# A change to a kernel

A Trainium2 kernel in Tile for eight cores. Each change is traced through the code before it is run; then its result is given, and at the end why.

## The reference

~~~python
import math
import jax, jax.numpy as jnp
from jax import lax
import numpy as np
D_MODEL = 1024
BATCH = 1
SEQ = 1024
DEPTH = 1
CHUNK = 64
N_META = 16
N_HEADS = 8
HEAD_DIM = 64
V_HEAD_DIM = 2 * HEAD_DIM
ATT_QK = N_HEADS * 2 * HEAD_DIM
ATT_V = N_HEADS * V_HEAD_DIM
CONV_CH = D_MODEL
CONV_K = 31
D_FF = 2816
FFN_CONV_K = 3
QB = 128
NEG_INF = -1e30
IN_COLS = 2 * ATT_QK + ATT_V + 2 * CONV_CH + 2 * D_MODEL
kernel_name = "hybrid_diffattn_conformer_conv_stream_block"
def _rms(x, w, eps=1e-6):
    xf = x.astype(jnp.float32)
    y = xf * lax.rsqrt(jnp.mean(xf * xf, axis=-1, keepdims=True) + eps)
    return (y * w.astype(jnp.float32)).astype(x.dtype)
def _layernorm(x, w, b, eps=1e-5):
    xf = x.astype(jnp.float32)
    mu = jnp.mean(xf, axis=-1, keepdims=True)
    xc = xf - mu
    y = xc * lax.rsqrt(jnp.mean(xc * xc, axis=-1, keepdims=True) + eps)
    return (y * w.astype(jnp.float32) + b.astype(jnp.float32)).astype(x.dtype)
def _causal_dwconv(x, w, b):
    k, c = w.shape
    y = lax.conv_general_dilated(
        x, w[:, None, :].astype(x.dtype), window_strides=(1,), padding=[(k - 1, 0)],
        dimension_numbers=('NWC', 'WIO', 'NWC'), feature_group_count=c)
    return y + b.astype(x.dtype)
def _diff_attention(q, k, v, lam, cid):
    b, lp = q.shape[0], q.shape[1]
    nblk = lp // QB
    qf = q.astype(jnp.float32) * (HEAD_DIM ** -0.5)
    kf = k.astype(jnp.float32)
    vf = v.astype(jnp.float32)
    def block(i):
        start = i * QB
        qb = lax.dynamic_slice_in_dim(qf, start, QB, axis=1)
        qc = lax.dynamic_slice_in_dim(cid, start, QB, axis=0)
        s = jnp.einsum('bqhmd,bkhmd->bhmqk', qb, kf)
        mask = cid[None, :] <= qc[:, None]
        p = jax.nn.softmax(jnp.where(mask, s, NEG_INF), axis=-1)
        a = p[:, :, 0] - lam * p[:, :, 1]
        return jnp.einsum('bhqk,bkhe->bqhe', a, vf)
    o = lax.map(block, jnp.arange(nblk))
    return jnp.moveaxis(o, 0, 1).reshape(b, lp, N_HEADS, V_HEAD_DIM)
def setup_float32(seed: int = 0) -> dict:
    key = jax.random.key(0)
    ks = jax.random.split(key, 24)
    f32 = jnp.float32
    nrm = lambda k, shape, scale: (jax.random.normal(k, shape, f32) * scale)
    gain = lambda k, shape: 1.0 + 0.05 * jax.random.normal(k, shape, f32)
    L = DEPTH
    return {
        "x": nrm(ks[0], (BATCH, SEQ, D_MODEL), 1.0),
        "meta_tokens": nrm(ks[1], (N_META, D_MODEL), 0.5),
        "norm_mix_w": gain(ks[2], (L, D_MODEL)),
        "w_in": nrm(ks[3], (L, D_MODEL, IN_COLS), D_MODEL ** -0.5),
        "lambda_q1": nrm(ks[4], (L, HEAD_DIM), 0.1),
        "lambda_k1": nrm(ks[5], (L, HEAD_DIM), 0.1),
        "lambda_q2": nrm(ks[6], (L, HEAD_DIM), 0.1),
        "lambda_k2": nrm(ks[7], (L, HEAD_DIM), 0.1),
        "subln_w": gain(ks[8], (L, V_HEAD_DIM)),
        "conv_dw_w": nrm(ks[9], (L, CONV_K, CONV_CH), CONV_K ** -0.5),
        "conv_dw_b": nrm(ks[10], (L, CONV_CH), 0.02),
        "conv_ln_w": gain(ks[11], (L, CONV_CH)),
        "conv_ln_b": nrm(ks[12], (L, CONV_CH), 0.02),
        "w_conv_out": nrm(ks[13], (L, CONV_CH, D_MODEL), CONV_CH ** -0.5),
        "w_out": nrm(ks[14], (L, D_MODEL, D_MODEL), D_MODEL ** -0.5),
        "norm_ffn_w": gain(ks[15], (L, D_MODEL)),
        "w_up": nrm(ks[16], (L, D_MODEL, 2 * D_FF), D_MODEL ** -0.5),
        "ffn_dw_w": nrm(ks[17], (L, FFN_CONV_K, 2 * D_FF), FFN_CONV_K ** -0.5),
        "ffn_dw_b": nrm(ks[18], (L, 2 * D_FF), 0.02),
        "w_down": nrm(ks[19], (L, D_FF, D_MODEL), D_FF ** -0.5),
        "norm_final_w": gain(ks[20], (D_MODEL,)),
    }
def reference_float32(x, meta_tokens, norm_mix_w, w_in, lambda_q1, lambda_k1, lambda_q2, lambda_k2,
              subln_w, conv_dw_w, conv_dw_b, conv_ln_w, conv_ln_b, w_conv_out, w_out,
              norm_ffn_w, w_up, ffn_dw_w, ffn_dw_b, w_down, norm_final_w):
    b, s, d = x.shape
    total = s + N_META
    lp = ((total + QB - 1) // QB) * QB
    meta = jnp.broadcast_to(meta_tokens[None].astype(x.dtype), (b, N_META, d))
    h = jnp.concatenate([meta, x], axis=1)
    h = jnp.pad(h, ((0, 0), (0, lp - total), (0, 0)))
    pos = jnp.arange(lp)
    cid = jnp.where(pos < N_META, 0, (pos - N_META) // CHUNK + 1)
    splits = [ATT_QK, 2 * ATT_QK, 2 * ATT_QK + ATT_V,
              2 * ATT_QK + ATT_V + 2 * CONV_CH, 2 * ATT_QK + ATT_V + 2 * CONV_CH + D_MODEL]
    for l in range(DEPTH):
        lambda_init = 0.8 - 0.6 * math.exp(-0.3 * l)
        n = _rms(h, norm_mix_w[l])
        z = n @ w_in[l]
        q, k, v, glu, g_att, g_conv = jnp.split(z, splits, axis=-1)
        lam = (jnp.exp(jnp.sum(lambda_q1[l].astype(jnp.float32) * lambda_k1[l].astype(jnp.float32)))
               - jnp.exp(jnp.sum(lambda_q2[l].astype(jnp.float32) * lambda_k2[l].astype(jnp.float32)))
               + lambda_init)
        q = q.reshape(b, lp, N_HEADS, 2, HEAD_DIM)
        k = k.reshape(b, lp, N_HEADS, 2, HEAD_DIM)
        v = v.reshape(b, lp, N_HEADS, V_HEAD_DIM)
        o = _diff_attention(q, k, v, lam, cid)
        y_att = (_rms(o, subln_w[l]) * (1.0 - lambda_init)).reshape(b, lp, ATT_V).astype(h.dtype)
        u = glu[..., :CONV_CH] * jax.nn.sigmoid(glu[..., CONV_CH:])
        u = _causal_dwconv(u, conv_dw_w[l], conv_dw_b[l])
        u = jax.nn.silu(_layernorm(u, conv_ln_w[l], conv_ln_b[l]))
        y_conv = u @ w_conv_out[l]
        m = jax.nn.sigmoid(g_att) * y_att + jax.nn.sigmoid(g_conv) * y_conv
        h = h + m @ w_out[l]
        n2 = _rms(h, norm_ffn_w[l])
        up = _causal_dwconv(n2 @ w_up[l], ffn_dw_w[l], ffn_dw_b[l])
        gate, val = jnp.split(up, 2, axis=-1)
        h = h + (jax.nn.silu(gate) * val) @ w_down[l]
    out = _rms(h, norm_final_w)
    return out[:, N_META:N_META + s]
_drawn_inputs = setup_float32
def setup_float32(seed=0):
    import zlib
    import numpy as np
    out = dict(_drawn_inputs(seed))
    spreads = {}
    factors = {'lambda_k1': 4.194,
     'lambda_q2': 4.465,
     'conv_dw_b': 4.839,
     'conv_ln_w': 2.966,
     'conv_ln_b': 8.0,
     'ffn_dw_b': 4.263,
     'subln_w': 3.628,
     'norm_ffn_w': 2.941}
    for name, (base, spread) in spreads.items():
        noise = np.random.default_rng([zlib.crc32(name.encode()), seed]).standard_normal(out[name].shape)
        drawn = base * np.exp(spread * noise) if base else spread * noise
        out[name] = __import__('jax').numpy.asarray(drawn.astype(out[name].dtype))
    for name, factor in factors.items():
        out[name] = (out[name] * factor).astype(out[name].dtype)
    return out
def setup_inputs():
    return {k: jnp.asarray(v).astype(jnp.bfloat16) for k, v in setup_float32(0).items()}
def reference(**inputs):
    out = reference_float32(**{k: v.astype(jnp.float32) for k, v in inputs.items()})
    return jax.tree.map(lambda v: v.astype(jnp.bfloat16), out)
~~~

## The kernel

This version passes the check below. Parts that the changes do not touch are left out, as marked.

~~~python
import concourse.bass as bass
import concourse.tile as tile
from concourse import mybir
from concourse.libnrt import PhysicalAddress, get_dma_mask_from_physical, logical_to_physical_core_id
from concourse.masks import make_identity
BF = mybir.dt.bfloat16
F32 = mybir.dt.float32
ACT = mybir.ActivationFunctionType
ALU = mybir.AluOpType
AX = mybir.AxisListType
GROUPS = [list(range(8))]
NP = 1040
CHUNKS = [(0, 400), (400, 784), (784, 1040)]
SEC = {"q": 0, "k": 1, "v": 2, "ga": 3, "gb": 4, "gatt": 5, "gconv": 6}
def input_shard_spec():
    ax = ("core_a", "core_b", "hbm")
    return {
        "conv_dw_w": (None, None, ax),
        "conv_dw_b": (None, ax),
    }
def kernel(tc, ins, outs):
    nc = tc.nc
    V, S, G, T, SY = nc.vector, nc.scalar, nc.gpsimd, nc.tensor, nc.sync
# ... lines 24 to 27 left out
    with ExitStack() as es:
        arena = es.enter_context(tc.tile_pool(name="arena", bufs=1))
        const = es.enter_context(tc.tile_pool(name="const", bufs=1))
        work = es.enter_context(tc.tile_pool(name="work", bufs=1))
        small = es.enter_context(tc.tile_pool(name="small", bufs=6))
        att_es = ExitStack()
        dram = es.enter_context(tc.tile_pool(name="dram", bufs=1, space=bass.MemoryType.DRAM))
        rot = att_es.enter_context(tc.tile_pool(name="rot", bufs=2))
        att = att_es.enter_context(tc.tile_pool(name="att", bufs=1))
        psum_es = ExitStack()
        pb = psum_es.enter_context(tc.tile_pool(name="pb", bufs=2, space=bass.MemoryType.PSUM))
        pa_ = psum_es.enter_context(tc.tile_pool(name="pa_", bufs=2, space=bass.MemoryType.PSUM))
        po_ = psum_es.enter_context(tc.tile_pool(name="po_", bufs=1, space=bass.MemoryType.PSUM))
        pf_ = psum_es.enter_context(tc.tile_pool(name="pf_", bufs=1, space=bass.MemoryType.PSUM))
        def psa(shape, dt, name):
            return pa_.tile(shape, dt, name=name, tag="a")
        def pso(shape, dt, name):
            return po_.tile(shape, dt, name=name, tag="o")
        def psf(shape, dt, name):
            return pf_.tile(shape, dt, name=name, tag="f")
        w_co = arena.tile([128, 8, 1024], BF, name="w_co", offset=0)
        w_o = arena.tile([128, 8, 1024], BF, name="w_o", offset=16384)
        nTh = [arena.tile([128, 8, 4, 128], BF, name=f"nT{h}", offset=90112 + 8192 * h) for h in range(2)]
        nTm = arena.tile([128, 8, 16], BF, name="nTm", offset=106496)
        wi = {}
        for n, s in SEC.items():
            wi[n] = arena.tile([128, 8, 128], BF, name=f"wi_{n}", offset=106752 + 2048 * s)
        XOFF = 32768
        U4OFF = 121088
        ident = const.tile([128, 128], BF, name="ident")
        make_identity(nc, ident[:])
        ones_inv = const.tile([128, 128], BF, name="ones_inv")
        V.memset(ones_inv[:], 1.0 / 1024)
        identf = const.tile([128, 128], F32, name="identf")
        V.tensor_copy(identf[:], ident[:])
        onesf = const.tile([128, 128], F32, name="onesf")
        V.memset(onesf[:], 1.0)
        onesb = const.tile([128, 128], BF, name="onesb")
        V.memset(onesb[:], 1.0)
        eps6 = const.tile([128, 1], F32, name="eps6")
        V.memset(eps6[:], 1e-6)
        warm = const.tile([128, 1], F32, name="warm")
        S.activation(warm[:], eps6[:], ACT.Sqrt)
        mhalf = const.tile([128, 1], F32, name="mhalf")
        V.memset(mhalf[:], -0.5)
        def rpow(o, i, eps):
            n = o.shape[0]
            G.tensor_single_scalar(o, i, eps, ALU.add)
            G.tensor_tensor(o, o, mhalf[:n], ALU.pow)
        xl = work.tile([128, 1024], BF, name="xl", tag="xl")
        xm = arena.tile([16, 1024], BF, name="xm", offset=49152)
        vecm = const.tile([8, 128], BF, name="vecm")
        vec1 = const.tile([128, 128], BF, name="vec1")
        vec2 = const.tile([128, 128], BF, name="vec2")
        def rows(name, n):
            a = ins[name]
            a = a[0] if len(a.shape) == 2 else a
            return a.rearrange("(r c) -> r c", c=128)
        def load_wi(n):
            src = ins["w_in"][0].rearrange("(k p) c -> p k c", p=128)
            return SY.dma_start(wi[n][:], src[:, :, bass.ds(pid * 128 + SEC[n] * 1024, 128)])
# ... lines 89 to 95 left out
        cw = const.tile([8, 4, 128], BF, name="cw")
# ... lines 97 to 99 left out
        VC1 = const.tile([128, 128], F32, name="VC1")
        VC2 = const.tile([128, 88], F32, name="VC2")
        upad = arena.tile([128, 1072], BF, name="upad", offset=129664)
        S1 = work.tile([128, 8, 2, 130], BF, name="S1")
        S2 = work.tile([128, 8, 130], BF, name="S2")
        kT = att.tile([128, NP], BF, name="kT")
        qT = att.tile([128, NP], BF, name="qT")
        sa = att.tile([128, NP], BF, name="sa")
        vx = att.tile([128, 9, 128], BF, name="vx")
# ... lines 109 to 111 left out
        xT = work.tile([128, 8, 130], BF, name="xT")
        ssc = const.tile([128, 4], F32, name="ssc")
        mine = [arena.tile([128, 4, 128], BF, name=f"mine{h}", offset=XOFF + 1024 * h) for h in range(2)]
        wmix = const.tile([128, 8], F32, name="wmix")
        wb = lambda a, b, n: wmix[:, a:b].unsqueeze(2).to_broadcast([128, b - a, n])
        sqj = rot.tile([128, 1024], BF, name="sqj", tag="at")
# ... lines 118 to 122 left out
        sqj = rot.tile([128, 1024], BF, name="sqj", tag="at")
# ... lines 124 to 130 left out
        ptl = pb.tile([128, 8, 128], BF, name="ptl", tag="s")
# ... lines 132 to 134 left out
        xn = rot.tile([128, 1024], BF, name="xn")
        pt = pb.tile([128, 8, 128], BF, name="pt", tag="s")
# ... lines 137 to 143 left out
        xnm = rot.tile([128, 1024], BF, name="xn")
# ... lines 145 to 160 left out
        def after_bcast(d):
            tc.add_manual_dep(d.ins, gate_in.ins.name,
                              mybir.DependencyInfo(mybir.DependencyClass.Sync, mybir.DependencyReason.DATA),
                              reason="after the gather has started")
# ... lines 165 to 168 left out
        lam4 = const.tile([128, 4, 64], BF, name="lam4")
# ... lines 170 to 176 left out
        subb = const.tile([128, 128], BF, name="subb")
# ... lines 178 to 183 left out
        hh = dram.tile([16, 1024], BF, name="hh")
        SY.dma_start(hh[0:2, :], ins["meta_tokens"][14:16, :])
        SY.dma_start(hh[2:16, :].rearrange("(s t) d -> s t d", t=2),
                    x[0].rearrange("(s t) d -> s t d", t=128)[0:7, 126:128, :])
        def pj(n, c, p, ks=range(8)):
            for k in ks:
                T.matmul(p.rearrange("p (n f) -> p n f", f=128), wi[n][:, k, :], nTh[k // 4][:, 4 * c:4 * c + 4, k % 4, :],
                         start=(k == 0), stop=(k == 7), skip_group_check=True)
        def pjm(n, p):
            for k in range(8):
                T.matmul(p, wi[n][:, k, :], nTm[:, k, :], start=(k == 0), stop=(k == 7), skip_group_check=True)
        th = rot.tile([128, 1024], BF, name="th", tag="xn")
        half = lambda c: slice(512 * c, 512 * c + 512)
        pg = {n: pb.tile([128, 1024], F32, name=f"pj_{n}", tag="s") for n in ("gb", "ga")}
# ... lines 198 to 204 left out
        thm = small.tile([128, 16], BF, name="thm")
# ... lines 206 to 217 left out
        U4 = arena.tile([128, 4, 1068], BF, name="U4", offset=U4OFF)
# ... lines 219 to 221 left out
        xh = work.tile([2, 1024], BF, name="xh")
        SY.dma_start(xh[:], hh[bass.ds(pid * 2, 2), :])
        maskq = const.tile([128, 128], BF, name="maskq")
        maskk = const.tile([128, 64], BF, name="maskk")
# ... lines 226 to 239 left out
        lnh = const.tile([128, 16], F32, name="lnh")
        V.tensor_single_scalar(lnh[:], VC1[:, 8:24], 0.5, ALU.mult)
        subw = const.tile([128, 128], F32, name="subw")
# ... lines 243 to 247 left out
        lp = const.tile([128, 2, 64], F32, name="lp")
        V.tensor_tensor(lp[:], lam4[:, 0::2, :], lam4[:, 1::2, :], ALU.mult)
        ls = const.tile([128, 2], F32, name="ls")
        V.tensor_reduce(ls[:], lp[:], AX.X, ALU.add)
        le = const.tile([128, 2], F32, name="le")
        S.activation(le[:], ls[:], ACT.Exp)
        nlam = const.tile([128, 1], F32, name="nlam")
        V.tensor_scalar(nlam[:], le[:, 1:2], le[:, 0:1], -0.2, ALU.subtract, ALU.add)
        cw4 = const.tile([128, 4, 8], F32, name="cw4")
        pq = pb.tile([128, 1024], F32, name="pj_q", tag="s")
# ... lines 258 to 262 left out
        S.activation(qT[:, 16:528], pq[:, half(0)], ACT.Copy, scale=0.125)
        pc = psa([128, 4, 8], BF, "pc")
        cwg = const.tile([8, 4, 4, 32], BF, name="cwg")
        V.tensor_copy(cwg[:], cw[:].rearrange("s r (g c) -> s g r c", g=4))
# ... lines 267 to 269 left out
        m32 = const.tile([128, 32], BF, name="m32")
# ... lines 271 to 273 left out
        WC = const.tile([128, 32, 32], BF, name="WC")
        G.tensor_tensor(WC[:], m32[:].unsqueeze(1).to_broadcast([128, 32, 32]),
                        cw4[:].rearrange("p g s -> p (g s)").unsqueeze(2).to_broadcast([128, 32, 32]), ALU.mult)
        def halo_x():
            pt2 = psa([128, 8, 2], BF, "ptl2")
            for k in range(8):
                T.transpose(pt2[:, k, :], xh[:, 128 * k:128 * (k + 1)], ident[0:2, 0:2])
            S.copy(xT[:, :, 0:2], pt2[:])
        def windows(dst, c):
            t0, t1 = CHUNKS[c]
            lo = max(t0, 16)
            s0 = (lo - 16) // 128
            n = (t1 - lo) // 128
            return dst[:, s0:s0 + n, 2:130], lo - t0
        def v3(p, off, n):
            return p[:, off:off + 128 * n].rearrange("p (n f) -> p n f", f=128)
        def do_v(g, mk):
            p = mk([128, 4, 128], F32, f"pv_{g}")
            if g == 2:
                for k in range(8):
                    T.matmul(p[:16, 0, :], nTm[:, k, :], wi["v"][:, k, :], start=(k == 0), stop=(k == 7))
                V.tensor_copy(vx[:16, 8, :], p[:16, 0, :])
                return
            for a in range(4):
                for k in range(8):
                    T.matmul(p[:, a, :], nTh[k // 4][:, 4 * g + a, k % 4, :], wi["v"][:, k, :],
                             start=(k == 0), stop=(k == 7))
            (S.copy if g == 1 else V.tensor_copy)(vx[:, 4 * g:4 * g + 4, :], p[:])
        gatt_p = {}
        def gatt_a(c, mk=psf):
            p = gatt_p[c] = mk([128, 512], F32, f"pj_gatt{c}")[:]
            pj("gatt", c, p, range(4))
            return lambda: None
        def gatt_b(c):
            p = gatt_p[c]
            pj("gatt", c, p, range(4, 8))
            ev = lambda: S.activation(sa[:, 16 + 512 * c:528 + 512 * c], p, ACT.Tanh, scale=0.5)
            return ev
        def do_gconv(c, mk=psf):
            if c == 2:
                p = OB[:, 416:432]
                pjm("gconv", p)
                pm = OB[:, 432:448]
                pjm("gatt", pm)
                S.activation(S1[:, 0, 1, 0:2], p[:, 14:16], ACT.Tanh, scale=0.5)
                S.activation(sa[:, 0:16], pm, ACT.Tanh, scale=0.5)
                return
            p = mk([128, 512], F32, f"pj_gconv{c}")
            pj("gconv", c, p[:])
            return lambda: S.activation(S1[:, 4 * c:4 * c + 4, 1, 2:130], v3(p, 0, 4), ACT.Tanh, scale=0.5)
        def do_conv(c, mk=psf):
            t0, t1 = CHUNKS[c]
            n = t1 - t0
            p = mk([128, 512], F32, f"cv{c}")
            for s in range(8):
                for g in range(4):
                    T.matmul(p[32 * g:32 * g + 32, 0:n], WC[:, g * 8 + s, :], U4[:, g, t0 + 4 * s:t0 + 4 * s + n],
                             start=(s == 0), stop=(s == 7), tile_position=(0, 32 * g))
            def ev():
                dst, off = windows(S1[:, :, 0, :], c)
                S.activation(dst, v3(p, off, dst.shape[1]), ACT.Identity, bias=cb)
                if c == 0:
                    S.activation(S1[:, 0, 0, 0:2], p[:, 14:16], ACT.Identity, bias=cb)
            return ev
        R1 = work.tile([128, 8, 2, 130], BF, name="R1", tag="R1")
        def ex1():
            G.tensor_copy(S1[:, 1:8, 0, 0:2], S1[:, 0:7, 0, 128:130])
            G.tensor_copy(S1[:, 1:8, 1, 0:2], S1[:, 0:7, 1, 128:130])
            with tc.collective(replica_groups=GROUPS, shared_outs=[R1[:]], sems=1) as cc:
                inc = cc.remote_dma_broadcast_einops(
                    R1[:].rearrange("p r a f -> p r (a f)"), S1[:].rearrange("p r a f -> p r (a f)"),
                    remote_sem=cc.sems[0], rearrange="R p S f -> S p R f")
                cc.wait_inc(cc.sems[0], inc, acquire=[R1[:]])
        P = [att.tile([128, 1152], BF, name=f"P{a}") for a in range(4)]
        OB = pso([128, 512], F32, "OB")
        OBb = OB[:].bitcast(BF)
        def gate(i):
            n = 4 if i == 0 else 1
            d = S2[:, i:i + n, 2:130]
            V.scalar_tensor_tensor(d, sa[:, 16 + 128 * i:16 + 128 * (i + n)].rearrange("p (n f) -> p n f", f=128), 1.0, d,
                                   ALU.add, ALU.mult)
        class Tl:
            def __init__(self, n, i):
                self.i, self.buf = i, n % 2
                self.nq, self.q0, self.nk = (16, 0, 0) if i < 0 else (128, 16 + 128 * i, 128 * (i + 1))
                self.n = self.nk + 16
                self.split = self.n > 1024
                self.nt = i + 2
                self.nmx = small.tile([128, 2], F32, name="nmx")
                self.l2 = small.tile([128, 2], F32, name="l2")
                self.cc = small.tile([128, 1], F32, name="cc")
                self.e0 = small.tile([128, 1], F32, name="e0")
                self.oss = small.tile([128, 1], F32, name="oss")
                self.ors = small.tile([128, 1], F32, name="ors")
# ... lines 368 to 370 left out
            def mt(self, m):
                if m == 0:
                    return OB[:, 400:416]
                if 1 not in self.sp2:
                    self.sp2[1] = psf([128, 16], F32, "mt1")
                return self.sp2[1][:]
            def S(self, m):
                nq, q0, nk = self.nq, self.q0, self.nk
                mm = slice(64 * m, 64 * m + 64)
                sp = self.sp[m] = pb.tile([128, 1024], F32, name=f"s{m}", tag="s")
                for k0 in range(0, nk, 512):
                    kn = min(512, nk - k0)
                    T.matmul(sp[:nq, k0:k0 + kn], qT[mm, q0:q0 + nq], kT[mm, 16 + k0:16 + k0 + kn],
                             start=True, stop=k0 + kn < nk, skip_group_check=True)
                if nk:
                    T.matmul(sp[:nq, nk - 64:nk], maskq[mm, :], maskk[mm, :], start=False, stop=True,
                             skip_group_check=True)
                dst = self.mt(m)[:nq] if self.split else sp[:nq, nk:nk + 16]
                T.matmul(dst, qT[mm, q0:q0 + nq], kT[mm, 0:16], start=True, stop=True, skip_group_check=True)
            def pz(self, m):
                G.memset(P[2 * m + self.buf][:self.nq, self.n:self.nk + 128], 0.0)
            def mx(self, m):
                nq = self.nq
                nn = self.nk if self.split else self.n
                V.tensor_reduce(self.nmx[:nq, m:m + 1], self.sp[m][:nq, 0:nn], AX.X, ALU.max, negate=True)
                if self.split:
                    nm2 = small.tile([128, 1], F32, name="nm2")
                    V.tensor_reduce(nm2[:], self.mt(m), AX.X, ALU.max, negate=True)
                    V.tensor_tensor(self.nmx[:, m:m + 1], self.nmx[:, m:m + 1], nm2[:], ALU.min)
            def ex(self, m):
                nq = self.nq
                Pm = P[2 * m + self.buf]
                nn = self.nk if self.split else self.n
                S.activation(Pm[:nq, 0:nn], self.sp[m][:nq, 0:nn], ACT.Exp, bias=self.nmx[:nq, m:m + 1],
                             accum_out=self.l2[:nq, m:m + 1])
                if self.split:
                    l3 = small.tile([128, 1], F32, name="l3")
                    S.activation(Pm[:nq, nn:nn + 16], self.mt(m), ACT.Exp, bias=self.nmx[:nq, m:m + 1],
                                 accum_out=l3[:nq])
                    V.tensor_tensor(self.l2[:nq, m:m + 1], self.l2[:nq, m:m + 1], l3[:nq], ALU.add)
            def c0(self):
                nq = self.nq
                V.tensor_tensor(self.cc[:nq], self.l2[:nq, 0:1], nlam[:nq], ALU.mult)
                G.tensor_scalar(self.e0[:nq], self.l2[:nq, 0:1], self.l2[:nq, 0:1], 1e-6, ALU.mult, ALU.mult)
            def d1(self):
                nq = self.nq
                rl = small.tile([128, 1], F32, name="rl")
                V.reciprocal(rl[:nq], self.l2[:nq, 1:2])
                self.D1 = rot.tile([128, 128], BF, name="D1")
                self.ATs = rot.tile([128, 9, 128], BF, name="ATs", tag="at")
                V.tensor_scalar(self.D1[:nq, :nq], ident[:nq, :nq], self.cc[:nq], rl[:nq], ALU.mult, ALU.mult)
            def AT(self, g0, pat=None, heat=0):
                nq = self.nq
                gn = min(4, self.nt - g0)
                if gn <= 0:
                    return lambda eng: None
                pat = psa([128, 4, 128], F32, "pat") if pat is None else pat
                for a in range(heat):
                    T.matmul(pat[:].rearrange("p a f -> p (a f)"), ident[:], qT[:, 0:512], start=True, stop=True, skip_group_check=True)
                for a in range(gn):
                    ks = slice(128 * (g0 + a), 128 * (g0 + a) + 128)
                    T.matmul(pat[:, a, :nq], P[self.buf][:nq, ks], ident[:nq, :nq], start=True, stop=False)
                    T.matmul(pat[:, a, :nq], P[2 + self.buf][:nq, ks], self.D1[:nq, :nq], start=False, stop=True)
                return lambda eng: eng(self.ATs[:, g0:g0 + gn, :nq], pat[:, 0:gn, :nq])
            def own_bank(self, b):
                self.po = b[:, 0:128]
                self.pot = b[:, 128:192].bitcast(BF)
            def AV(self):
                nq, nt = self.nq, self.nt
                for kt in range(nt):
                    T.matmul(self.po[:nq, :], self.ATs[:, kt, :nq], vx[:, kt if kt < nt - 1 else 8, :],
                             start=(kt == 0), stop=(kt == nt - 1), skip_group_check=True)
            def sq(self):
                nq = self.nq
                osq = rot.tile([128, 128], F32, name="osq")
                S.activation(osq[:nq], self.po[:nq], ACT.Square, scale=128 ** -0.5, accum_out=self.oss[:nq])
                G.tensor_tensor(self.ors[:nq], self.oss[:nq], self.e0[:nq], ALU.add)
                G.tensor_tensor(self.ors[:nq], self.ors[:nq], mhalf[:nq], ALU.pow)
            def fin_a(self):
                nq = self.nq
                on = rot.tile([128, 128], BF, name="on")
                V.scalar_tensor_tensor(on[:nq], self.po[:nq], self.ors[:nq], subw[:nq], ALU.mult, ALU.mult)
                self.on = on
            def fin_p(self):
                nq = self.nq
                T.transpose(self.pot[:, :nq], self.on[:nq, :], ident[:nq, :nq])
            def fin_b(self):
                i = self.i
                if i < 0:
                    V.scalar_tensor_tensor(S2[:, 0, 0:2], sa[:, 14:16], 1.0, self.pot[:, 14:16], ALU.add, ALU.mult)
                elif i in (7, 0, 1, 2, 3):
                    V.tensor_copy(S2[:, i, 2:130], self.pot)
                else:
                    V.scalar_tensor_tensor(S2[:, i, 2:130], sa[:, self.q0:self.q0 + 128], 1.0, self.pot, ALU.add, ALU.mult)
        w_in_flight = [last_u4, last_u4]
        def load_w(dst, src):
            d = SY.dma_start(dst, src)
            tc.add_manual_dep(d.ins, w_in_flight[-2].ins.name,
                              mybir.DependencyInfo(mybir.DependencyClass.Sync, mybir.DependencyReason.DATA),
                              reason="pace")
            w_in_flight.append(d)
        for w, n in ((w_co, "w_conv_out"), (w_o, "w_out")):
            src = ins[n][0].rearrange("(k p) c -> p k c", p=128)
            for k in range(0, 8, 2):
# ... lines 475 to 477 left out
        for b in range(11):
            for h in range(2):
                idx = 2 * b + h
                off = 32768 + 4096 * idx if idx < 14 else 90112 + 4096 * (idx - 14)
                wu[b, h] = arena.tile([128, 8, 256], BF, name=f"wu{idx}", offset=off)
        wd = {}
        def load_u(idx):
            b, h = idx // 2, idx % 2
            load_w(wu[b, h][:], wu_src[:, :, 2816 * h + 256 * b:2816 * h + 256 * (b + 1)])
        wd_src = ins["w_down"][0].rearrange("(i p) c -> p i c", p=128)
        def load_d(b):
            wd[b] = arena.tile([128, 2, 1024], BF, name=f"wd{b}", offset=122880 + 4096 * b if b < 3 else 4096 * (b - 3))
            load_w(wd[b][:], wd_src[:, 2 * b:2 * b + 2, :])
        def hold_loads(after):
            w_in_flight.append(after)
            w_in_flight.append(after)
        wf = const.tile([128, 1024], BF, name="wf")
        load_w(wf[:], ins["norm_final_w"][:].unsqueeze(0).to_broadcast([128, 1024]))
        load_u(0)
        load_u(1)
        b8 = lambda a: a.unsqueeze(1).to_broadcast([128, 8, 130])
        def tstat(p, c, src):
            for o, lo in ((0, 2), (1, 0)):
                for k in range(8):
                    T.matmul(p[:, c + o:c + o + 1], src[:, k, lo:lo + 128], ones_inv[:, 0:1], start=(k == 0), stop=(k == 7))
        def spread(p, cols, dt=F32):
            n = len(cols)
            idn, one = (identf, onesf) if dt == F32 else (ident, onesb)
            R = work.tile([128, 2, 128], dt, name=f"R{dt}")
            Rh = work.tile([2, 2, 2], dt, name=f"Rh{dt}")
            for a, col in enumerate(cols):
                V.tensor_scalar(R[:, a, :], idn[:], col[:, 0:1], None, ALU.mult)
                V.tensor_scalar(Rh[:, a, :], idn[0:2, 0:2], col[0:2, 1:2], None, ALU.mult)
            T.matmul(p[:, 0:128 * n], one[:], R[:, 0:n, :].rearrange("p a f -> p (a f)"), start=True, stop=True)
            T.matmul(p[:, 256:256 + 2 * n], one[0:2, :], Rh[:, 0:n, :].rearrange("p a f -> p (a f)"), start=True, stop=True)
        usq = work.tile([128, 8, 130], BF, name="usq", tag="usq")
        z2 = work.tile([128, 2, 8, 130], BF, name="z", tag="z")
        z = z2[:, 0]
        thz = work.tile([128, 8, 130], BF, name="thz", tag="thz")
        st = work.tile([128, 4], F32, name="st")
        var = work.tile([128, 2], F32, name="var")
        prs = work.tile([128, 2, 130], BF, name="prs")
        def ln1():
            hold["r1"] = G.tensor_tensor(usq[:, 0:4], R1[:, 0:4, 0, :], R1[:, 0:4, 0, :], ALU.mult)
            S.activation(usq[:, 4:8], R1[:, 4:8, 0, :], ACT.Square)
        hold = {}
        def ln2():
            hold["pst"] = pst = OB[:, 448:452]
            tstat(pst, 0, R1[:, :, 0, :])
            tstat(pst, 2, usq)
        def ln2b(c):
            if c == 0:
                V.tensor_copy(st[:], hold["pst"])
            elif c == 1:
                V.tensor_tensor(var[:], st[:, 0:2], st[:, 0:2], ALU.mult)
            elif c == 2:
                V.tensor_tensor(var[:], st[:, 2:4], var[:], ALU.subtract)
            else:
                V.tensor_scalar(var[:], var[:], 0.0, 1e-5, ALU.max, ALU.add)
                G.tensor_tensor(var[:], var[:], mhalf[:].to_broadcast([128, 2]), ALU.pow)
        def ln3():
            pr = psf([128, 260], F32, "pr")
            spread(pr, [var, st], BF)
            hold["pr"] = pr
        def ln3b():
            pr = hold["pr"]
            S.copy(prs[:, :, 2:130], pr[:, 0:256].rearrange("p (a f) -> p a f", a=2))
            S.copy(prs[:, :, 0:2], pr[:, 256:260].rearrange("p (a f) -> p a f", a=2))
        def ln4(c):
            for eng, a, b in ((V, 0, 6), (G, 6, 8)):
                bc = lambda c: prs[:, c, :].unsqueeze(1).to_broadcast([128, b - a, 130])
                if c == 0:
                    eng.tensor_tensor(z[:, a:b], R1[:, a:b, 0, :], bc(1), ALU.subtract)
                else:
                    eng.tensor_tensor(z[:, a:b], z[:, a:b], bc(0), ALU.mult)
        def ln5(ks):
            for k in ks:
                if k not in (4, 5):
                    V.tensor_scalar(z[:, k, :], z[:, k, :], lnh[:, k:k + 1], lnh[:, 8 + k:9 + k], ALU.mult, ALU.add)
                else:
                    S.activation(z[:, k, :], z[:, k, :], ACT.Identity, scale=lnh[:, k:k + 1], bias=lnh[:, 8 + k:9 + k])
        def ln5b():
            S.activation(thz[:], z, ACT.Tanh)
        def ln6(h):
            ks = slice(4 * h, 4 * h + 4)
            V.scalar_tensor_tensor(usq[:, ks], thz[:, ks], 1.0, z[:, ks], ALU.add, ALU.mult)
        m2 = work.tile([128, 8, 130], BF, name="m2", tag="m2")
        GRP = ((0, 3), (3, 3), (6, 2))
        def dgroup(w, rhs, n):
            j0, jn = GRP[n]
            p = (psa if n % 2 else psf)([128, 3, 130], F32, "dm")
            for a in range(jn):
                for k in range(8):
                    T.matmul(p[:, a, :], w[:, k, 128 * (j0 + a):128 * (j0 + a + 1)], rhs[:, k, :],
                             start=(k == 0), stop=(k == 7))
            return j0, jn, p[:, 0:jn, :]
        def post_co(g):
            j, n, p = g
            V.scalar_tensor_tensor(m2[:, j:j + n, :], R1[:, j:j + n, 1, :], 1.0, p, ALU.add, ALU.mult)
        vcp, scp = V.tensor_copy, S.copy
        order = [7, 0, 1, 2, 6, 5, 4, 3, -1]
# ... lines 579 to 582 left out
        tl[0].S(0)
        tl[0].mx(0)
        tl[0].S(1)
        tl[0].ex(0)
        tl[0].mx(1)
        do_v(0, psa)
        tl[0].ex(1)
        tl[1].S(0)
        tl[1].mx(0)
        tl[1].ex(0)
        do_v(1, psa)
        do_v(2, psa)
        tl[1].S(1)
        def two(a, b):
            def ev():
                a()
                b()
            return ev
        fill = [
            (lambda: do_gconv(0, psf), lambda: (do_gconv(2), do_gconv(1, psa))[1], {}),
            (lambda: do_conv(0, psf), lambda: do_conv(1, psa), {}),
            (lambda: do_conv(2, psf), None, {"end": [ex1]}),
            (lambda: gatt_a(1), None, {"evac": [halo_x], "end": [ln1]}),
            (lambda: gatt_b(1), None, {"evac": [ln2, lambda: ln2b(0)], "end": [lambda: ln2b(1)]}),
            (None, None, {"c0": [lambda: ln2b(2)], "mx1": [lambda: ln2b(3)], "evac": [ln3],
                          "end": [ln3b]}),
            (None, None, {"mx1": [lambda: ln4(0)], "evac": [lambda: ln4(1)], "end": [lambda: gate(7)]}),
        ]
        co = {}
        def co_block(j):
            g = (0, 0, 0, 1, 1, 1, 2, 2)[j]
            if j in (0, 3, 6):
                co[g] = (psf if g == 2 else psa)([128, 3, 130], F32, f"dm{g}")
            for k in range(8):
                T.matmul(co[g][:, j - 3 * g, :], w_co[:, k, 128 * j:128 * j + 128], usq[:, k, :],
                         start=(k == 0), stop=(k == 7))
        tl[2] = Tl(2, order[2])
        tl[2].S(0)
        for n in range(7):
            fa, fb, side = fill[n]
            def do(place):
                for f in side.get(place, ()):
                    f()
            old, prev, cur, nxt, nn = tl.get(n - 2), tl.get(n - 1), tl[n], tl[n + 1], tl[n + 2]
            cur.c0()
            do("c0")
            cur.d1()
            nxt.mx(1)
            do("mx1")
            nxt.ex(1)
            do("ex1")
            if old:
                old.fin_a()
            do("fin_a")
            nn.mx(0)
            e0 = cur.AT(0, heat=2 if n >= 3 else 0)
            e1 = cur.AT(4)
            if old:
                old.fin_p()
            nn.S(1)
            if old:
                old.fin_b()
            e0(scp)
            e1(vcp)
            cur.AT(8)(vcp)
            nn.pz(0)
            nn.pz(1)
            nn.ex(0)
            do("evac")
            f1 = fa() if fa else None
            if prev:
                prev.AV()
# ... lines 655 to 661 left out
            if n >= 2:
                if f1:
                    f1()
                if fb:
                    fb()()
            do("end")
            if n == 3:
                hold_loads(hold["r1"])
                for idx in range(2, 14):
                    load_u(idx)
        c5, c6, c7, c8 = tl[5], tl[6], tl[7], tl[8]
        c7.c0()
        c7.d1()
        c6.own_bank(psf([128, 512], F32, "pol"))
        c6.AV()
        c8.mx(1)
        c8.ex(1)
        c6.sq()
        e0 = c7.AT(0, heat=2)
        e1 = c7.AT(4)
        c8.c0()
        c8.d1()
        c7.own_bank(pb.tile([128, 1024], F32, name="pol7", tag="s")[:, 0:512])
        b8 = pb.tile([128, 1024], F32, name="pol8", tag="s")
        c8.own_bank(b8[:, 512:1024])
        e8 = c8.AT(0, b8[:, 0:512].rearrange("p (a f) -> p a f", a=4))
        e0(scp)
        e1(vcp)
        e8(vcp)
        ln5(range(8))
        c7.AV()
        c8.AV()
        c7.sq()
        c8.sq()
        ln5b()
        gatt_a(0, psa)
        c5.fin_a()
        c6.fin_a()
        c5.fin_p()
        c6.fin_p()
        c5.fin_b()
        c6.fin_b()
        gev = gatt_b(0)
        c7.fin_a()
        c8.fin_a()
        gev()
        c7.fin_p()
        c8.fin_p()
        ln6(0)
        c7.fin_b()
        c8.fin_b()
        ln6(1)
        gate(0)
        V.tensor_copy(S2[:, 1:8, 0:2], S2[:, 0:7, 128:130])
        R2 = work.tile([128, 8, 130], BF, name="R2")
        with tc.collective(replica_groups=GROUPS, shared_outs=[R2[:]], sems=1) as cc:
            inc = cc.remote_dma_broadcast_einops(R2[:], S2[:], remote_sem=cc.sems[0], rearrange="R p S f -> S p R f")
            cc.wait_inc(cc.sems[0], inc, acquire=[R2[:]])
        mT = work.tile([128, 8, 130], BF, name="mT")
        for j in range(8):
            co_block(j)
            if j in (2, 5, 7):
                g = j // 3
                post_co((GRP[g][0], GRP[g][1], co[g][:, 0:GRP[g][1], :]))
        for j, n in GRP:
            got_r2 = V.tensor_tensor(mT[:, j:j + n], m2[:, j:j + n], R2[:, j:j + n], ALU.add)
        h2 = work.tile([128, 8, 130], F32, name="h2", tag="z")
        hsq = work.tile([128, 8, 130], BF, name="hsq", tag="usq")
        hw = work.tile([128, 8, 130], BF, name="hw", tag="R1")
        def post_o(j, n, p):
            V.scalar_tensor_tensor(h2[:, j:j + n, :], p, 0.5, xT[:, j:j + n, :], ALU.mult, ALU.add)
            S.activation(hsq[:, j:j + n, :], h2[:, j:j + n, :], ACT.Square)
            V.tensor_tensor(hw[:, j:j + n, :], h2[:, j:j + n, :], wffn[:, j:j + n].unsqueeze(2).to_broadcast([128, n, 130]),
                            ALU.mult)
        for n in range(3):
            post_o(*dgroup(w_o, mT, n))
        S.activation(warm[:], eps6[:], ACT.Silu)
        hb = work.tile([128, 8, 128], BF, name="hb", tag="m2")
        S.copy(hb[:], h2[:, :, 2:130])
        r2 = work.tile([128, 2], F32, name="r2")
        r2b = work.tile([128, 130], F32, name="r2b")
        n2 = work.tile([128, 8, 130], BF, name="n2", tag="thz")
        psum_es.close()
        att_es.close()
        rot = es.enter_context(tc.tile_pool(name="ffn", bufs=2, reuse_waits="tile"))
        hold_loads(got_r2)
        for b, us in ((0, ()), (1, ()), (2, ()), (3, ()), (4, (14, 15)), (5, (16, 17)), (6, (18, 19)), (7, (20, 21)), (8, ()), (9, ()), (10, ())):
            load_d(b)
            for idx in us:
                load_u(idx)
        with tc.tile_pool(name="pa", bufs=1, space=bass.MemoryType.PSUM) as pa, \
                tc.tile_pool(name="pu", bufs=6, space=bass.MemoryType.PSUM) as pu:
            acc = [pa.tile([128, 512], F32, name=f"acc{h}") for h in range(2)]
            RAW = 4
            ups, aTs = {}, {}
            def up(i, h):
                b, o = i // 2, 128 * (i % 2)
                if h == 0:
                    ups[i] = pu.tile([128, 2, 130], F32, name="up")
                src = hw if i < RAW else n2
                for k in range(8):
                    T.matmul(ups[i][:, h, :], wu[b, h][:, k, o:o + 128], src[:, k, :], start=(k == 0), stop=(k == 7))
            gs = {}
            def st_n(i):
                pn = rot.tile([128, 2, 130], F32, name="pn")
                V.tensor_tensor(pn[:], ups[i][:], r2b[:].unsqueeze(1).to_broadcast([128, 2, 130]), ALU.mult)
                ups[i] = pn
            def st_a(i):
                gs[i] = []
                for h in range(2):
                    ci = 22 * h + i
                    g0 = rot.tile([128, 128], F32, name=f"g0{h}")
                    S.activation(g0[:], ups[i][:, h, 2:130], ACT.Identity, bias=bff[:, ci:ci + 1], scale=fw[2][:, ci:ci + 1])
                    gs[i].append(g0)
            def st_b(i):
                for t, h in ((1, 0), (1, 1), (0, 0), (0, 1)) if i < 21 else ((1, 0), (0, 0), (1, 1), (0, 1)):
                    ci = 22 * h + i
                    g1 = rot.tile([128, 128], F32, name=f"g{t}{h}b")
                    V.scalar_tensor_tensor(g1[:], ups[i][:, h, t:t + 128], fw[t][:, ci:ci + 1], gs[i][h][:],
                                           ALU.mult, ALU.add)
                    gs[i][h] = g1
            def st_c(i):
                sg = rot.tile([128, 128], F32, name="sg")
                S.activation(sg[:], gs[i][0][:], ACT.Silu)
                aTs[i] = rot.tile([128, 128], BF, name="aT", bufs=3)
                (G if i < 21 else V).tensor_tensor(aTs[i][:], sg[:], gs[i][1][:], ALU.mult)
            def down(i):
                for h in range(2):
                    T.matmul(acc[h][:], aTs[i][:], wd[i // 2][:, i % 2, 512 * h:512 * h + 512],
                             start=(i == 0), stop=False, skip_group_check=True)
                if i == 0:
                    for j in range(8):
                        T.matmul(acc[j // 4][:, 128 * (j % 4):128 * (j % 4) + 128], hb[:, j, :], ident[:], start=False, stop=False,
                                 skip_group_check=True)
            up(0, 0)
            stt = pu.tile([128, 2, 130], F32, name="up")
            tstat(stt[:, 0, :], 0, hsq)
            V.tensor_single_scalar(r2[:], stt[:, 0, 0:2], 1e-6, ALU.add)
            G.tensor_tensor(r2[:], r2[:], mhalf[:].to_broadcast([128, 2]), ALU.pow)
            up(0, 1)
            up(1, 0)
            up(1, 1)
            spr = pu.tile([128, 2, 130], F32, name="up")[:].rearrange("p a f -> p (a f)")
# ... lines 805 to 829 left out
            fss = small.tile([128, 3], F32, name="fss")
            accw = [rot.tile([128, 512], F32, name=f"accw{h}", bufs=1) for h in range(2)]
            fin = [rot.tile([128, 512], BF, name=f"fin{h}", bufs=1) for h in range(2)]
            for h in range(2):
                fs = rot.tile([128, 512], BF, name="fs")
# ... lines 835 to 842 left out
        fall = [[arena.tile([128, len(g), 512], BF, name=f"fall{a}{h}", offset=90112 + 2048 * (4 * h + a)) for h in range(2)]
# ... lines 844 to 871 left out
~~~

## The check

Each version is built for the chip and then run in the instruction-level simulator with its race detector on. The run must end, and the outputs must be finite and agree with the reference within bounds. A version can fail by a data race, a semaphore race, a deadlock, NaN or inf, wrong values, a read of memory that it has not written, or a refusal by the build. The simulator fills memory that was never written with NaN and refuses most reads of bytes that still belong to an earlier tile. Tile gives a tile its slot at its first write; tiles of one tag take their slots in the order in which the code first writes them, while other ready work may be reordered; a deadlock over slots is found when the kernel is built. The race detector takes semaphore waits and drains, with what follows from them, as order. Queue order serves between TensorE's matmuls and transposes, except in the row-tile case below; on another engine it does not order a compute instruction's write after an earlier compute instruction's read, whatever the distance. It also counts as data races, when nothing orders them, two engines on one PSUM bank and 32-partition quadrant, reads included; two matmuls from different row tiles of one tiling mode into one bank and quadrant; and two Pool instructions in which different Q7 cores both read or both write the same 16 partitions, the cores being counted from each operand's start partition. A wait on an engine's compute instruction covers its earlier compute instructions. Most reads of SBUF or PSUM bytes last written under another tensor's name are refused, padding included.

## Change 1, to the kernel above

~~~diff
--- before.py
+++ after.py
@@ -604,18 +604,18 @@
             (lambda: do_conv(2, psf), None, {"end": [ex1]}),
             (lambda: gatt_a(1), None, {"evac": [halo_x], "end": [ln1]}),
             (lambda: gatt_b(1), None, {"evac": [ln2, lambda: ln2b(0)], "end": [lambda: ln2b(1)]}),
-            (None, None, {"c0": [lambda: ln2b(2)], "mx1": [lambda: ln2b(3)], "evac": [ln3],
-                          "end": [ln3b]}),
-            (None, None, {"mx1": [lambda: ln4(0)], "evac": [lambda: ln4(1)], "end": [lambda: gate(7)]}),
+            (None, None, {"c0": [lambda: ln2b(2)], "d1": [lambda: ln2b(3)], "S1": [ln3], "evac": [ln3b]}),
+            (None, None, {"mx1": [lambda: ln4(0)], "evac": [lambda: ln4(1)], "end": [lambda: ln5((4, 5))]}),
         ]
         co = {}
-        def co_block(j):
-            g = (0, 0, 0, 1, 1, 1, 2, 2)[j]
-            if j in (0, 3, 6):
-                co[g] = (psf if g == 2 else psa)([128, 3, 130], F32, f"dm{g}")
-            for k in range(8):
-                T.matmul(co[g][:, j - 3 * g, :], w_co[:, k, 128 * j:128 * j + 128], usq[:, k, :],
-                         start=(k == 0), stop=(k == 7))
+        def co_block(g):
+            co[g] = (psf if g == 2 else psa)([128, 3, 130], F32, f"dm{g}")
+            j0, jn = GRP[g]
+            for ks in ((range(4), range(4, 8)) if g == 0 else (range(8),)):
+                for j in range(jn):
+                    for k in ks:
+                        T.matmul(co[g][:, j, :], w_co[:, k, 128 * (j0 + j):128 * (j0 + j) + 128], usq[:, k, :],
+                                 start=(k == 0), stop=(k == 7), skip_group_check=True)
         tl[2] = Tl(2, order[2])
         tl[2].S(0)
         for n in range(7):
@@ -627,19 +627,20 @@
             cur.c0()
             do("c0")
             cur.d1()
+            do("d1")
             nxt.mx(1)
             do("mx1")
             nxt.ex(1)
             do("ex1")
+            nn.mx(0)
             if old:
                 old.fin_a()
-            do("fin_a")
-            nn.mx(0)
             e0 = cur.AT(0, heat=2 if n >= 3 else 0)
             e1 = cur.AT(4)
             if old:
                 old.fin_p()
             nn.S(1)
+            do("S1")
             if old:
                 old.fin_b()
             e0(scp)
@@ -677,6 +678,7 @@
         c8.mx(1)
         c8.ex(1)
         c6.sq()
+        gate(7)
         e0 = c7.AT(0, heat=2)
         e1 = c7.AT(4)
         c8.c0()
@@ -688,7 +690,7 @@
         e0(scp)
         e1(vcp)
         e8(vcp)
-        ln5(range(8))
+        ln5((0, 1, 2, 3, 6, 7))
         c7.AV()
         c8.AV()
         c7.sq()
@@ -710,21 +712,21 @@
         ln6(0)
         c7.fin_b()
         c8.fin_b()
-        ln6(1)
         gate(0)
         V.tensor_copy(S2[:, 1:8, 0:2], S2[:, 0:7, 128:130])
+        ln6(1)
         R2 = work.tile([128, 8, 130], BF, name="R2")
         with tc.collective(replica_groups=GROUPS, shared_outs=[R2[:]], sems=1) as cc:
             inc = cc.remote_dma_broadcast_einops(R2[:], S2[:], remote_sem=cc.sems[0], rearrange="R p S f -> S p R f")
             cc.wait_inc(cc.sems[0], inc, acquire=[R2[:]])
         mT = work.tile([128, 8, 130], BF, name="mT")
-        for j in range(8):
-            co_block(j)
-            if j in (2, 5, 7):
-                g = j // 3
-                post_co((GRP[g][0], GRP[g][1], co[g][:, 0:GRP[g][1], :]))
-        for j, n in GRP:
-            got_r2 = V.tensor_tensor(mT[:, j:j + n], m2[:, j:j + n], R2[:, j:j + n], ALU.add)
+        for g in range(3):
+            co_block(g)
+            if g == 2:
+                for j, n in GRP[0:2]:
+                    V.tensor_tensor(mT[:, j:j + n], m2[:, j:j + n], R2[:, j:j + n], ALU.add)
+            post_co((GRP[g][0], GRP[g][1], co[g][:, 0:GRP[g][1], :]))
+        got_r2 = V.tensor_tensor(mT[:, 6:8], m2[:, 6:8], R2[:, 6:8], ALU.add)
         h2 = work.tile([128, 8, 130], F32, name="h2", tag="z")
         hsq = work.tile([128, 8, 130], BF, name="hsq", tag="usq")
         hw = work.tile([128, 8, 130], BF, name="hw", tag="R1")
~~~

### Trace

1. The diff, in order.
 - Fill entry n=5: `ln2b(3)` moves from "mx1" to a new place "d1", `ln3` from "evac" to a new place "S1", `ln3b` from "end" to "evac". Touches `var`, `st`, `pr` (PSUM tag "f", one slot), `prs`.
 - Fill entry n=6: "end" becomes `ln5((4, 5))` instead of `gate(7)`. Touches `z[:, 4:6]`.
 - `co_block` takes a group number and, for g=0, runs k in two halves with j between. Touches `co[g]` (tags "a", "a", "f"), `usq`, `w_co`.
 - The loop gains `do("d1")` and `do("S1")`, loses `do("fin_a")`, and puts `nn.mx(0)` before `old.fin_a()`.
 - `gate(7)` is put after `c6.sq()`.
 - The tail `ln5` covers 0, 1, 2, 3, 6, 7.
 - `ln6(1)` goes after the `S2` halo copy.
 - The mT adds are split around `post_co` of group 2.

2. Fill n=5. Is `var` complete when `ln3` reads it? At n=5 the order is "c0": `ln2b(2)` writes `var` by subtraction; "d1": `ln2b(3)` does the max/add on `V` and the pow on `G`; "S1": `spread(pr, [var, st], BF)` reads `var` and `st`. `st` came from `ln2b(0)` at n=4 and the first `var` from `ln2b(1)` at n=4. Writes precede reads in code order, and Tile makes the semaphores. `ln3b` at "evac" reads `hold["pr"]`, set at "S1" of the same trip. `prs` is first read by `ln4(0)` at n=6. All names are set before use.

3. Slot of tag "f" with `ln3` earlier. The previous user is `gatt_a(1)` at n=3, evacuated by the closure that `gatt_b(1)` returns, called at `f1()` in n=4. `pr` then takes the slot at n=5 and is last read by `ln3b` in n=5. The next user printed is "pol" after the loop. Only a `split` tile takes `mt1` from this tag, and that is i=7, tile 0, with `self.n` = 1040. No cycle arises: the spread matmuls wait on `V.tensor_scalar` writes of R, which wait on `G`'s pow, which waits on `V` work issued at "d1". None of those waits for a later TensorE instruction; `nxt.mx(1)` and `nn.mx(0)`, ahead of them on `V`, need scores issued before "S1". Closed.

4. Fill n=6. `ln5((4, 5))` takes the `else` arm: an in-place `S.activation(z[:, k, :], ...)` with `lnh` columns 4, 5, 12, 13. In trip 6, `ln4(0)` at "mx1" and `ln4(1)` at "evac" write z[:, 0:6] on `V` and z[:, 6:8] on `G`, before "end". The tail `ln5` covers the other six blocks, all on `V`. Together they make 0 to 7 once each, and `ln5b` comes after both. Each block is scaled exactly once.

5. `gate(7)` moved. It computes S2[:, 7, 2:130] = (sa[:, 912:1040] + 1) times itself. That S2 block is written by `fin_b` of tile 0 (i=7) when it is `old`, at n=2; `sa[:, 528:1040]` by `gatt_b(1)`'s evacuation at n=4. The new place is after the loop, and the readers, the halo copy from S2[:, 0:7] and the R2 broadcast, come later still. Still one call.

6. Loop changes. Does a fill entry still use "fin_a"? The printed places are "end", "evac", "c0", "mx1", "d1", "S1"; every one has a `do` call. Moving `nn.mx(0)` ahead of `old.fin_a()` swaps two `V` instructions: one reads the new score tile written by an earlier `S(0)`, the other `old.po`, written by AV in an earlier trip. Neither feeds the other. The left-out lines 655 to 661 assign `po`; nothing in this step rests on them.

7. `ln6(1)` after the halo copy: it writes usq[:, 4:8] from thz and z, both complete after `ln5b`. The first reader of usq afterwards is `co_block(0)`, later in the code. The order of two unrelated `V` outputs changes, no more.

8. `co_block(0)` by hand. `co[0]` is [128, 3, 130] F32: 390 words, 1560 bytes per partition, within one 2048-byte bank. j=0 takes words 0 to 129, j=1 words 130 to 259, j=2 words 260 to 389, on all four quadrants. The outer loop is `ks`, then `j`, then `k`, with `start=(k == 0)`.
 - ks = range(4), j=0: k=0 has start, k=1..3 add. Words 0..129 hold the sum over k=0..3, bits set.
 - ks = range(4), j=1: k=0 has start. Question: what does that do to words 0..129? The Trainium skill on PSUM states that a first_mm matmul clears the written bits, not the data, over the whole 2 KiB bank across the quadrants it writes. So the bits of words 0..129 become clear; words 130..259 end set.
 - ks = range(4), j=2: k=0 has start and clears the bank again. Words 260..389 end set; 0..259 are clear.
 - ks = range(4, 8), j=0: k=4 has start=False. Bits of words 0..129 are clear, so it overwrites and sets the bits; k=5..7 add. The result is the sum over k=4..7 alone, and k=0..3 is lost.
 - ks = range(4, 8), j=1: the same, the k=0..3 sum is lost.
 - ks = range(4, 8), j=2: bits are set, so k=4 adds. This block is complete.

9. Could the interleaving be harmless, as in code that passes? `do_conv` also interleaves four groups, but at `p[32 * g:32 * g + 32, ...]`, one quadrant each, and each start clears its own quadrant's bits. `gatt_a`/`gatt_b` split k in halves too, but with a single group over its whole bank. The old `co_block` ran all eight k of one j before the next j's start. In the new g=0 three groups are open in one bank and the same quadrants, each with its own start. `skip_group_check=True` on the new matmuls asks for the group check to be skipped. The PSUM page says such a loss raises no error.

10. Groups 1 and 2 use `(range(8),)`: each j finishes k=0..7 before the next start, and finished data is not cleared. Columns match: `128 * (j0 + j)` gives 384, 512, 640 and 768, 896. `co[2]` takes tag "f" after pol, whose last reader is `c6.fin_b`. `co[0]` and `co[1]` use the two "a" slots once the gatt0 and pat tiles are evacuated.

11. The mT order: for g=2, mT[:, 0:6] is added after `post_co` of 0 and 1, then `post_co(2)`, then mT[:, 6:8]. R2 does not depend on these steps. m2 is written before each read.

12. Size of the damage. Output blocks 0 and 1 of the conv projection, 256 of 1024 channels, keep only half of their contraction for every token. `post_co` multiplies that by the gate, mT carries it through `w_out`, and h2 is wrong in every channel. With `conv_ln_w` scaled by 2.966 the conv branch is not small: the missing half is of order one per affected channel, and h changes by tenths against values near one. The numbers stay finite, since the lost sums are replaced by other valid sums.

13. Weighing. Slots, names and dependences of the moved statistics close. The fault in step 8 occurs on every schedule, since TensorE runs its matmuls in program order. The forecast is a completed run with finite outputs that miss the reference.

Verdict before the run: it gives wrong values (chance of passing: 4 in 100).

### Result

The version gave wrong values.

~~~text
AssertionError: relative error 2.486539e-01 > 2e-2
assert 0.24865392819170773 < 0.02
~~~

## Trying a fix

Step 8 found this fault. The 2.486539e-01 relative error against the 2e-2 bound comes from `co[0]`, where the starts of j=1 and j=2 precede the second k half. The bank needs one start for its three disjoint column groups, issued first; this keeps the split order.

~~~diff
--- before.py
+++ after.py
@@ -616,5 +616,5 @@
                     for k in ks:
                         T.matmul(co[g][:, j, :], w_co[:, k, 128 * (j0 + j):128 * (j0 + j) + 128], usq[:, k, :],
-                                 start=(k == 0), stop=(k == 7), skip_group_check=True)
+                                 start=(k == 0 and j == 0), stop=(k == 7), skip_group_check=True)
         tl[2] = Tl(2, order[2])
         tl[2].S(0)
~~~

Only j=0, k=0 clears the bank's bits. The first matmuls of j=1 and j=2 find them clear and overwrite their disjoint columns; every later one adds, so each block sums k=0 to 7. Groups 1 and 2 follow the same rule. The new risk is that old bank contents are counted as read where start is false. No instruction or byte is added, and the completed run makes a hidden race unlikely. Chance of passing: 88 in 100.

The patched version passed the check.

The run confirms the cause: only the start of j=1 and j=2 changed, and the wrong values are gone (the patched version was not run on a chip). The patch cures the fault. It adds no order and gives up nothing of the change: group 0 keeps its two k halves, and the moved statistics stay. The feared refusal, old bank contents counted as read, did not occur. Groups 1 and 2 would have been right with a start per block.

## Why change 1 failed

The deciding rule is the Trainium skill's PSUM page: a first matmul clears the written bits, not the data, over its whole bank in the quadrants it writes, and a later matmul without that flag overwrites where the bit is clear. Before the change, `co_block` took one j per call and ran all eight k before the next start. The page measured this loss on trn2 with no error raised, so the failing version would give wrong values on a chip too.

The trace in hindsight. The forecast was right. Step 8 decided it, and its word ranges and k halves recount correctly; step 9 rightly separates `do_conv`, whose four groups lie in different quadrants.

Step 5 is false in one place: it names as readers of block 7 "the halo copy from S2[:, 0:7] and the R2 broadcast". That slice ends at block 6, so of the two only the broadcast reads block 7. Step 6 says that the left-out lines 655 to 661 assign `po`, which nothing printed shows.

Step 12's "order one" and "tenths" are guesses; the run gives only one overall relative error. Step 13's "every schedule" assumes that the scheduler keeps the printed matmul order, which nothing printed states for disjoint columns. The patch rests on the same order: its one start, j=0 and k=0, has to run before the other matmuls of its bank. The patched version keeps all the other hunks as printed and passes, so together they hold in the check; none was tested alone.

To carry over. When a change splits or reorders the matmuls of several groups that share one PSUM bank and quadrant, check that no group's start falls between another group's first and last matmul, above all where the group check is skipped.
